# HGRN intra-chunk level scores: later-half queries only, both heads of a pair packed in one PSUM bank, one predicated copy per level

A Trainium2 kernel in raw Bass, reviewed for correctness before it was run.

## The reference

~~~python
import jax, jax.numpy as jnp
from jax import lax
import numpy as np
D_MODEL = 1024
BATCH = 1
SEQ = 512
DEPTH = 2
N_MIXERS = 2
N_HGRN_LAYERS = (DEPTH + 1) // 2
N_ATTN_LAYERS = DEPTH // 2
HGRN_EXPAND = 128
HGRN_HEADS = D_MODEL // HGRN_EXPAND
HGRN_KEY_DIM = HGRN_EXPAND
HGRN_VAL_DIM = D_MODEL // HGRN_HEADS
HGRN_QK_WIDTH = HGRN_HEADS * HGRN_KEY_DIM
HGRN_V_WIDTH = HGRN_HEADS * HGRN_VAL_DIM
HGRN_IN_WIDTH = 2 * HGRN_QK_WIDTH + 2 * HGRN_V_WIDTH
HGRN_CHUNK = 64
ATTN_HEAD_DIM = 128
DILATED_GROUPS = ((128, 1), (512, 4), (2048, 16))
HEADS_PER_GROUP = 4
N_GROUPS = len(DILATED_GROUPS)
ATTN_HEADS = HEADS_PER_GROUP * N_GROUPS
ATTN_WIDTH = ATTN_HEADS * ATTN_HEAD_DIM
ROPE_THETA = 10000.0
D_FF = ((8 * D_MODEL // 3 + 255) // 256) * 256
NORM_EPS = 1e-6
def rmsnorm(x, gain):
    xf = x.astype(jnp.float32)
    y = xf * lax.rsqrt(jnp.mean(xf * xf, axis=-1, keepdims=True) + NORM_EPS)
    return (y * gain.astype(jnp.float32)).astype(x.dtype)
def rope_tables(seq_len):
    inv_freq = 1.0 / (ROPE_THETA ** (jnp.arange(0, ATTN_HEAD_DIM, 2, dtype=jnp.float32) / ATTN_HEAD_DIM))
    pos = jnp.arange(seq_len, dtype=jnp.float32)
    ang = pos[:, None] * inv_freq[None, :]
    return jnp.cos(ang)[:, None, :], jnp.sin(ang)[:, None, :]
def apply_rope(x, cos, sin):
    xf = x.astype(jnp.float32)
    x1, x2 = jnp.split(xf, 2, axis=-1)
    out = jnp.concatenate([x1 * cos - x2 * sin, x2 * cos + x1 * sin], axis=-1)
    return out.astype(x.dtype)
def hgrn2_mixer(u, w_in, lower_bound, out_gain, w_out):
    B, S, _ = u.shape
    H, K, V, C = HGRN_HEADS, HGRN_KEY_DIM, HGRN_VAL_DIM, HGRN_CHUNK
    proj = u @ w_in
    q, f, i, g = jnp.split(proj, [HGRN_QK_WIDTH, 2 * HGRN_QK_WIDTH, 2 * HGRN_QK_WIDTH + HGRN_V_WIDTH], axis=-1)
    lb = lower_bound.astype(jnp.float32)
    forget = lb + (1.0 - lb) * jax.nn.sigmoid(f.astype(jnp.float32))
    key = 1.0 - forget
    log_f = jnp.log(forget)
    query = jax.nn.silu(q.astype(jnp.float32))
    value = i.astype(jnp.float32)
    def to_chunks(t, d):
        return t.reshape(B, S // C, C, H, d).transpose(1, 0, 3, 2, 4)
    xs = (to_chunks(query, K), to_chunks(key, K), to_chunks(value, V), to_chunks(log_f, K))
    causal = jnp.tril(jnp.ones((C, C), dtype=bool))[:, :, None]
    def chunk_step(state, inp):
        qc, kc, vc, gc = inp
        b = jnp.cumsum(gc, axis=2)
        o_inter = jnp.einsum('bhck,bhkv->bhcv', qc * jnp.exp(b), state)
        diff = b[:, :, :, None, :] - b[:, :, None, :, :]
        decay = jnp.exp(jnp.where(causal, diff, -jnp.inf))
        scores = jnp.einsum('bhtk,bhsk,bhtsk->bhts', qc, kc, decay)
        o_intra = jnp.einsum('bhts,bhsv->bhtv', scores, vc)
        b_last = b[:, :, -1, :]
        k_to_end = kc * jnp.exp(b_last[:, :, None, :] - b)
        new_state = jnp.exp(b_last)[..., None] * state + jnp.einsum('bhck,bhcv->bhkv', k_to_end, vc)
        return new_state, o_inter + o_intra
    state0 = jnp.zeros((B, H, K, V), dtype=jnp.float32)
    _, o = lax.scan(chunk_step, state0, xs)
    o = o.transpose(1, 0, 3, 2, 4).reshape(B, S, H, V)
    o = rmsnorm(o, out_gain)
    o = o * jax.nn.silu(g.astype(jnp.float32)).reshape(B, S, H, V)
    return o.reshape(B, S, H * V).astype(u.dtype) @ w_out
def dilated_window_group(q, k, v, window, dilation):
    B, S, Hg, D = q.shape
    span = window // dilation
    L = S // dilation
    nb = -(-L // span)
    Lp = nb * span
    def to_blocks(t):
        t = t.reshape(B, L, dilation, Hg, D).transpose(0, 2, 3, 1, 4)
        t = jnp.pad(t, ((0, 0), (0, 0), (0, 0), (0, Lp - L), (0, 0)))
        return t.reshape(B, dilation, Hg, nb, span, D)
    qb, kb, vb = to_blocks(q), to_blocks(k), to_blocks(v)
    def with_prev(t):
        prev = jnp.pad(t, ((0, 0), (0, 0), (0, 0), (1, 0), (0, 0), (0, 0)))[:, :, :, :-1]
        return jnp.concatenate([prev, t], axis=4)
    kw, vw = with_prev(kb), with_prev(vb)
    scores = jnp.einsum('bdhnqe,bdhnke->bdhnqk', qb, kw, preferred_element_type=jnp.float32) * (D ** -0.5)
    blk = jnp.arange(nb)[:, None, None] * span
    qpos = blk + jnp.arange(span)[None, :, None]
    kpos = blk - span + jnp.arange(2 * span)[None, None, :]
    mask = (kpos <= qpos) & (kpos >= qpos - span) & (kpos >= 0)
    scores = jnp.where(mask, scores, -jnp.inf)
    m = jnp.max(scores, axis=-1, keepdims=True)
    p = jnp.exp(scores - m)
    l = jnp.sum(p, axis=-1, keepdims=True)
    out = jnp.einsum('bdhnqk,bdhnke->bdhnqe', p, vw.astype(jnp.float32)) / l
    lse = (m + jnp.log(l))[..., 0]
    out = out.reshape(B, dilation, Hg, Lp, D)[:, :, :, :L].transpose(0, 3, 1, 2, 4).reshape(B, S, Hg, D)
    lse = lse.reshape(B, dilation, Hg, Lp)[:, :, :, :L].transpose(0, 3, 1, 2).reshape(B, S, Hg)
    return out, lse
def dilated_attention_mixer(u, w_qkv, w_out, cos, sin):
    B, S, _ = u.shape
    qkv = (u @ w_qkv).reshape(B, S, 3, ATTN_HEADS, ATTN_HEAD_DIM)
    q = apply_rope(qkv[:, :, 0], cos, sin)
    k = apply_rope(qkv[:, :, 1], cos, sin)
    v = qkv[:, :, 2]
    outs, lses = [], []
    for gi, (window, dilation) in enumerate(DILATED_GROUPS):
        hs = slice(gi * HEADS_PER_GROUP, (gi + 1) * HEADS_PER_GROUP)
        o_g, lse_g = dilated_window_group(q[:, :, hs], k[:, :, hs], v[:, :, hs], window, dilation)
        outs.append(o_g)
        lses.append(lse_g)
    o = jnp.stack(outs, axis=2)
    lse = jnp.stack(lses, axis=2)
    alpha = jax.nn.softmax(lse, axis=2)
    o = (o * alpha[..., None]).reshape(B, S, ATTN_WIDTH).astype(u.dtype)
    return o @ w_out
def swiglu_ffn(u, w_in, w_down):
    gate, up = jnp.split(u @ w_in, 2, axis=-1)
    return (jax.nn.silu(gate) * up) @ w_down
def first_inputs(seed: int = 0) -> dict:
    key = jax.random.key(seed)
    ks = jax.random.split(key, 13)
    f32 = jnp.float32
    def dense(k, shape, fan_in):
        return jax.random.normal(k, shape, f32) * (fan_in ** -0.5)
    def gain(k, shape):
        return 1.0 + 0.02 * jax.random.normal(k, shape, f32)
    return {
        "x": jax.random.normal(ks[0], (BATCH, SEQ, D_MODEL), f32),
        "norm_mix": gain(ks[1], (DEPTH, D_MODEL)),
        "norm_ffn": gain(ks[2], (DEPTH, D_MODEL)),
        "hgrn_w_in": dense(ks[3], (N_HGRN_LAYERS, D_MODEL, HGRN_IN_WIDTH), D_MODEL),
        "hgrn_lb_logits": 0.5 * jax.random.normal(ks[4], (DEPTH + 1, HGRN_QK_WIDTH), f32),
        "hgrn_out_norm": gain(ks[5], (N_HGRN_LAYERS, HGRN_VAL_DIM)),
        "hgrn_w_out": dense(ks[6], (N_HGRN_LAYERS, HGRN_V_WIDTH, D_MODEL), HGRN_V_WIDTH),
        "attn_w_qkv": dense(ks[7], (N_ATTN_LAYERS, D_MODEL, 3 * ATTN_WIDTH), D_MODEL),
        "attn_w_out": dense(ks[8], (N_ATTN_LAYERS, ATTN_WIDTH, D_MODEL), ATTN_WIDTH),
        "ffn_w_in": dense(ks[9], (DEPTH, D_MODEL, 2 * D_FF), D_MODEL),
        "ffn_w_down": dense(ks[10], (DEPTH, D_FF, D_MODEL), D_FF),
        "final_norm": gain(ks[11], (D_MODEL,)),
    }
def first_block(x, norm_mix, norm_ffn, hgrn_w_in, hgrn_lb_logits, hgrn_out_norm, hgrn_w_out,
              attn_w_qkv, attn_w_out, ffn_w_in, ffn_w_down, final_norm):
    lb_table = jnp.cumsum(jax.nn.softmax(hgrn_lb_logits.astype(jnp.float32), axis=0), axis=0)
    cos, sin = rope_tables(x.shape[1])
    h = x
    for layer in range(DEPTH):
        u = rmsnorm(h, norm_mix[layer])
        if layer % N_MIXERS == 0:
            a = layer // N_MIXERS
            mix = hgrn2_mixer(u, hgrn_w_in[a], lb_table[layer], hgrn_out_norm[a], hgrn_w_out[a])
        else:
            a = layer // N_MIXERS
            mix = dilated_attention_mixer(u, attn_w_qkv[a], attn_w_out[a], cos, sin)
        h = h + mix
        h = h + swiglu_ffn(rmsnorm(h, norm_ffn[layer]), ffn_w_in[layer], ffn_w_down[layer])
    return rmsnorm(h, final_norm)
DEPTH_2 = 1
D_RNN = D_MODEL
RG_HEADS = 4
RG_BLOCK = D_RNN // RG_HEADS
RG_C = 8.0
CONV4_WIDTH = 4
D_CONV = D_MODEL
CONV3_WIDTH = 3
D_FF_2 = ((8 * D_MODEL + 3 * 256 - 1) // (3 * 256)) * 256
PLE_DIM = 256
EPS = 1e-6
IN_SPLITS = (D_RNN, D_RNN, D_CONV, D_CONV, D_CONV, D_MODEL, D_MODEL)
W_IN = sum(IN_SPLITS)
IN_OFFSETS = tuple(int(v) for v in np.cumsum(IN_SPLITS)[:-1])
def rmsnorm_2(x, g):
    xf = x.astype(jnp.float32)
    y = xf * lax.rsqrt(jnp.mean(xf * xf, axis=-1, keepdims=True) + EPS)
    return (y * g.astype(jnp.float32)).astype(x.dtype)
def causal_depthwise_conv(x, w):
    k_w = w.shape[0]
    t = x.shape[1]
    xp = jnp.pad(x, ((0, 0), (k_w - 1, 0), (0, 0)))
    y = xp[:, 0:t] * w[0]
    for k in range(1, k_w):
        y = y + xp[:, k:k + t] * w[k]
    return y
def block_diag_linear(x, w, b):
    bsz, t, _ = x.shape
    xh = x.reshape(bsz, t, RG_HEADS, RG_BLOCK)
    y = jnp.einsum("bthi,hij->bthj", xh, w) + b
    return y.reshape(bsz, t, RG_HEADS * RG_BLOCK)
def rg_lru(x, w_r, b_r, w_i, b_i, lam):
    r = jax.nn.sigmoid(block_diag_linear(x, w_r, b_r).astype(jnp.float32))
    i = jax.nn.sigmoid(block_diag_linear(x, w_i, b_i).astype(jnp.float32))
    log_a = -RG_C * r * jax.nn.softplus(-lam.astype(jnp.float32))
    a = jnp.exp(log_a)
    mult = jnp.sqrt(-jnp.expm1(2.0 * log_a))
    u = mult * (i * x.astype(jnp.float32))
    def step(h, au):
        a_t, u_t = au
        h = a_t * h + u_t
        return h, h
    h0 = jnp.zeros((x.shape[0], x.shape[2]), jnp.float32)
    _, hs = lax.scan(step, h0, (jnp.swapaxes(a, 0, 1), jnp.swapaxes(u, 0, 1)))
    return jnp.swapaxes(hs, 0, 1).astype(x.dtype)
def hybrid_layer(x, p_i, g_mix, w_in, conv4_w, conv4_b, w_rg_r, b_rg_r, w_rg_i, b_rg_i,
                 lru_lambda, conv3_w, w_out, g_ffn, w_gate_up, w_down, g_ple, w_ple_gate, w_ple):
    h = rmsnorm_2(x, g_mix)
    z = h @ w_in
    rnn_x, rnn_y, conv_b, conv_c, conv_x, gate_rnn, gate_conv = jnp.split(z, IN_OFFSETS, axis=-1)
    rnn_x = causal_depthwise_conv(rnn_x, conv4_w) + conv4_b
    y_rnn = jax.nn.gelu(rnn_y) * rg_lru(rnn_x, w_rg_r, b_rg_r, w_rg_i, b_rg_i, lru_lambda)
    y_conv = conv_b * causal_depthwise_conv(conv_c * conv_x, conv3_w)
    merged = jax.nn.sigmoid(gate_rnn) * y_rnn + jax.nn.sigmoid(gate_conv) * y_conv
    x = x + merged @ w_out
    h = rmsnorm_2(x, g_ffn)
    g, u = jnp.split(h @ w_gate_up, 2, axis=-1)
    x = x + (jax.nn.silu(g) * u) @ w_down
    gate = jax.nn.sigmoid(rmsnorm_2(x, g_ple) @ w_ple_gate)
    x = x + gate * (p_i @ w_ple)
    return x
def second_inputs(seed: int = 0) -> dict:
    key = jax.random.key(seed)
    ks = jax.random.split(key, 20)
    def nrm(k, shape, fan_in):
        return jax.random.normal(k, shape, jnp.float32) * (fan_in ** -0.5)
    def gain(k, shape):
        return 1.0 + 0.05 * jax.random.normal(k, shape, jnp.float32)
    def bias(k, shape):
        return 0.02 * jax.random.normal(k, shape, jnp.float32)
    x = jax.random.normal(ks[0], (BATCH, SEQ, D_MODEL), jnp.float32)
    p = jax.random.normal(ks[1], (DEPTH_2, BATCH, SEQ, PLE_DIM), jnp.float32)
    g_mix = gain(ks[2], (DEPTH_2, D_MODEL))
    w_in = nrm(ks[3], (DEPTH_2, D_MODEL, W_IN), D_MODEL)
    conv4_w = nrm(ks[4], (DEPTH_2, CONV4_WIDTH, D_RNN), CONV4_WIDTH)
    conv4_b = bias(ks[5], (DEPTH_2, D_RNN))
    w_rg_r = nrm(ks[6], (DEPTH_2, RG_HEADS, RG_BLOCK, RG_BLOCK), RG_BLOCK)
    b_rg_r = bias(ks[7], (DEPTH_2, RG_HEADS, RG_BLOCK))
    w_rg_i = nrm(ks[8], (DEPTH_2, RG_HEADS, RG_BLOCK, RG_BLOCK), RG_BLOCK)
    b_rg_i = bias(ks[9], (DEPTH_2, RG_HEADS, RG_BLOCK))
    a_c = jax.random.uniform(ks[10], (DEPTH_2, D_RNN), jnp.float32, minval=0.9, maxval=0.999)
    a0 = a_c ** (1.0 / RG_C)
    lru_lambda = jnp.log(a0) - jnp.log1p(-a0)
    conv3_w = nrm(ks[11], (DEPTH_2, CONV3_WIDTH, D_CONV), CONV3_WIDTH)
    w_out = nrm(ks[12], (DEPTH_2, D_MODEL, D_MODEL), D_MODEL)
    g_ffn = gain(ks[13], (DEPTH_2, D_MODEL))
    w_gate_up = nrm(ks[14], (DEPTH_2, D_MODEL, 2 * D_FF_2), D_MODEL)
    w_down = nrm(ks[15], (DEPTH_2, D_FF_2, D_MODEL), D_FF_2)
    g_ple = gain(ks[16], (DEPTH_2, D_MODEL))
    w_ple_gate = nrm(ks[17], (DEPTH_2, D_MODEL, D_MODEL), D_MODEL)
    w_ple = nrm(ks[18], (DEPTH_2, PLE_DIM, D_MODEL), PLE_DIM)
    g_final = gain(ks[19], (D_MODEL,))
    return {"x": x, "p": p, "g_mix": g_mix, "w_in": w_in, "conv4_w": conv4_w,
            "conv4_b": conv4_b, "w_rg_r": w_rg_r, "b_rg_r": b_rg_r, "w_rg_i": w_rg_i,
            "b_rg_i": b_rg_i, "lru_lambda": lru_lambda, "conv3_w": conv3_w, "w_out": w_out,
            "g_ffn": g_ffn, "w_gate_up": w_gate_up, "w_down": w_down, "g_ple": g_ple,
            "w_ple_gate": w_ple_gate, "w_ple": w_ple, "g_final": g_final}
def second_block(x, p, g_mix, w_in, conv4_w, conv4_b, w_rg_r, b_rg_r, w_rg_i, b_rg_i,
              lru_lambda, conv3_w, w_out, g_ffn, w_gate_up, w_down, g_ple, w_ple_gate,
              w_ple, g_final):
    for i in range(DEPTH_2):
        x = hybrid_layer(x, p[i], g_mix[i], w_in[i], conv4_w[i], conv4_b[i], w_rg_r[i],
                         b_rg_r[i], w_rg_i[i], b_rg_i[i], lru_lambda[i], conv3_w[i], w_out[i],
                         g_ffn[i], w_gate_up[i], w_down[i], g_ple[i], w_ple_gate[i], w_ple[i])
    return rmsnorm_2(x, g_final)
def setup_inputs(seed=0):
    out = dict(first_inputs(seed))
    for name, value in second_inputs(seed + 1).items():
        if name != "x":
            out[name + "_2"] = value
    return out
def reference(
    x, norm_mix, norm_ffn, hgrn_w_in, hgrn_lb_logits, hgrn_out_norm, hgrn_w_out, attn_w_qkv,
    attn_w_out, ffn_w_in, ffn_w_down, final_norm, p_2, g_mix_2, w_in_2, conv4_w_2, conv4_b_2,
    w_rg_r_2, b_rg_r_2, w_rg_i_2, b_rg_i_2, lru_lambda_2, conv3_w_2, w_out_2, g_ffn_2,
    w_gate_up_2, w_down_2, g_ple_2, w_ple_gate_2, w_ple_2, g_final_2,
):
    x = first_block(
        x, norm_mix, norm_ffn, hgrn_w_in, hgrn_lb_logits, hgrn_out_norm, hgrn_w_out, attn_w_qkv,
        attn_w_out, ffn_w_in, ffn_w_down, final_norm,
    )
    return second_block(
        x, p_2, g_mix_2, w_in_2, conv4_w_2, conv4_b_2, w_rg_r_2, b_rg_r_2, w_rg_i_2, b_rg_i_2,
        lru_lambda_2, conv3_w_2, w_out_2, g_ffn_2, w_gate_up_2, w_down_2, g_ple_2, w_ple_gate_2,
        w_ple_2, g_final_2,
    )
_drawn_inputs = setup_inputs
def setup_inputs(seed=0):
    import zlib
    import numpy as np
    out = dict(_drawn_inputs(seed))
    spreads = {}
    factors = {'hgrn_out_norm': 3.08,
     'b_rg_r_2': 61.482,
     'b_rg_i_2': 32.893,
     'g_ple_2': 7.301,
     'norm_ffn': 3.586,
     'attn_w_qkv': 3.229,
     'attn_w_out': 3.226}
    for name, (base, spread) in spreads.items():
        noise = np.random.default_rng([zlib.crc32(name.encode()), seed]).standard_normal(out[name].shape)
        drawn = base * np.exp(spread * noise) if base else spread * noise
        out[name] = __import__('jax').numpy.asarray(drawn.astype(out[name].dtype))
    for name, factor in factors.items():
        out[name] = (out[name] * factor).astype(out[name].dtype)
    return out
~~~

## The kernel before

This version passed the check below.

Parts that the change does not touch are left out, as marked.

~~~python
from contextlib import ExitStack
import numpy as np
import concourse.bass as bass
from concourse import mybir
F32 = mybir.dt.float32
F32R = mybir.dt.float32r
U8 = mybir.dt.uint8
ALU = mybir.AluOpType
ACT = mybir.ActivationFunctionType
AX_X = mybir.AxisListType.X
P = 128
S = 512
DM = 1024
KC = DM // P
DFF = 2816
FT = DFF // P
TT = S // P
HG = 8
AH = 12
GH = 4
PLE = 256
PANEL = 2048
HALF = PANEL // KC
LEVELS = (64, 32, 16, 8, 4, 2, 1)
EPS = 1e-6
ATT_SCALE = 128 ** -0.5
MASKED = -1e30
RG_C = 8.0
V_NORM = 0
V_LB = V_NORM + 9 * KC
V_HG = V_LB + 3 * KC
V_C4W = V_HG + 1
V_C4B = V_C4W + 4 * KC
V_BR = V_C4B + KC
V_BI = V_BR + KC
V_LAM = V_BI + KC
V_C3W = V_LAM + KC
V_ALL = V_C3W + 3 * KC
# ... lines 39 to 62 left out
GAIN = [V_NORM + KC * m for m in range(5)] + [V_NORM + KC * (m + 1) for m in range(5, 8)]
TWIN = 4
OUT_SPLIT = 6
PAN = panel_plan()
GRP = group_plan()
PAIRS = HG // 2
STEPS = len(LEVELS) + 1
# ... lines 70 to 75 left out
MIX = mixer_order()
HOUT = len(MIX)
# ... lines 78 to 103 left out
FIRST_CUTS = (0, 2, 4, KC)
def build(nc, wall, x_t, p_t, vecs_d, ident_d, cs_d, lmask_d, amask_d, sel_d, out_t):
    with ExitStack() as ctx:
        UNIT = 4 * S
        def sb(name, shape, dt=F32):
            return ctx.enter_context(nc.sbuf_tensor(name, shape, dt))
        def sem(name):
            return ctx.enter_context(nc.semaphore(name))
# ... lines 112 to 124 left out
        ones = sb("ones", [P, P])
        ident = sb("ident", [P, P])
        vecs = sb("vecs", [P, V_ALL])
        eps = sb("eps", [P, 1])
        lb = sb("lb", [P, 6, KC])
        spl = sb("spl", [P, 6, KC])
        lmask = sb("lmask", [P, len(LEVELS) + 1, P], U8)
        amask = sb("amask", [P, 4, P])
        sel = sb("sel", [GH, GH, P])
        mst = sb("mst", [P, AH, TT])
        lst = sb("lst", [P, AH, TT])
        cols = sb("cols", [P, 8, TT])
        k_endt, state = (t[:, 0:3 * P].rearrange("p (c d) -> p c d", d=P) for t in (ssq, ssq2))
        sb("pad", [P, 16])
        region["u"] = (nc.sbuf_base + 31) // 32 * 32
        sb("region_u", [P, 2 * KC * S])
        region["a"] = (nc.sbuf_base + 31) // 32 * 32
        sb("region_a", [P, 2 * FT * S])
        def place(name, where, unit, shape, dt=F32):
            return nc.alloc_sbuf_tensor_at(name, shape, dt, offset=region[where] + int(unit * UNIT))
        u_hi = place("u_hi", "u", 0, [P, KC, S], F32R)
        u_lo = place("u_lo", "u", KC, [P, KC, S], F32R)
        act_hi = place("act_hi", "a", 0, [P, FT, S], F32R)
        act_lo = place("act_lo", "a", FT, [P, FT, S], F32R)
        o_hi = place("o_hi", "a", 0, [P, HG, S], F32R)
        forget = place("forget", "a", 6, [P, 2 * S])
        o_lo = place("o_lo", "a", 8, [P, HG, S], F32R)
        query = place("query", "a", 14, [P, 2 * S])
        q_dec = [place(f"q_dec{e}", "a", 16 + 2 * e, [P, 2 * S]) for e in range(2)]
        key = [place(f"key{e}", "a", 20 + 2 * e, [P, 2 * S]) for e in range(2)]
        decay = [place(f"decay{e}", "a", 24 + 2 * e, [P, 2 * S]) for e in range(2)]
        val = place("val", "a", 28, [P, TT, DM])
        gate = place("gate", "a", 36, [P, 4, S])
        scores = [place(f"scores{n}", "a", 40 + n, [P, S]) for n in range(4)]
        lmask_f = place("lmask_f", "a", 41, [P, len(LEVELS) + 1, P])
        aqk = place("aqk", "a", 0, [P, 2 * AH, S])
        av = place("av", "a", 24, [P, 3, TT, S])
        o_raw = place("o_raw", "a", 0, [P, AH, S])
        ao_hi = place("ao_hi", "a", 12, [P, AH, S], F32R)
        ao_lo = place("ao_lo", "a", 24, [P, AH, S], F32R)
        cs = place("cs", "a", 36, [P, 2, S])
        rot = place("rot", "a", 38, [P, 2, S])
        s_ab = [place("s_a", "a", 40, [P, TT, P]), place("s_b", "a", 41, [P, TT, P])]
        pt_a = place("pt_a", "a", 42, [P, TT, P])
        pt_b = place("pt_b", "a", 43, [P, TT, P])
        mrow = place("mrow", "a", 12, [GH, 3, S])
        lrow = place("lrow", "a", 12, [GH, 3, S])
        erow = place("erow", "a", 36, [GH, 3, S])
        trow = place("trow", "a", 39, [GH, S])
        x4 = place("x4", "a", 0, [P, KC, S])
        x4_hi = place("x4_hi", "a", 8, [P, KC, S], F32R)
        x4_lo = place("x4_lo", "a", 16, [P, KC, S], F32R)
        rr = place("rr", "a", 24, [P, KC, S])
        cc = place("cc", "a", 32, [P, KC, S])
        m2 = place("m2", "a", 8, [P, KC, S])
        m_hi = place("m_hi", "a", 8, [P, KC, S], F32R)
        m_lo = place("m_lo", "a", 16, [P, KC, S], F32R)
        asq = place("asq", "a", 40, [P, 2, S])
        gel = place("gel", "a", 42, [P, 2, S])
        side = place("side", "a", 0, [P, KC, S])
        sgate = place("sgate", "a", 8, [P, KC, S])
        sq8 = place("sq8", "a", 16, [P, KC, S])
        p_hi = place("p_hi", "ssq2", 0, [P, 2, S], F32R)
        p_lo = place("p_lo", "un", 0, [P, 2, S], F32R)
        PB = [ctx.enter_context(nc.psum_tensor(f"bank{i}", [P, S], F32)) for i in range(8)]
        MS = PB[4]
        def pair(g):
            return PB[2 * (g % 2)], PB[2 * (g % 2) + 1]
        def token_bank(n_th, t):
            return PB[6 + t] if n_th == 0 and t < 2 else PB[t]
        raw_loaded = [sem("raw_loaded0"), sem("raw_loaded1")]
        x_loaded = [sem(f"x_loaded{j}") for j in range(KC // 2)]
# ... lines 197 to 238 left out
        fsig_ready = sem("fsig_ready")
        lev_done = sem("lev_done")
        lev_free = sem("lev_free")
        qdec_ready = sem("qdec_ready")
        kend_ready = sem("kend_ready")
# ... lines 244 to 297 left out
        sgate_ready = sem("sgate_ready")
        gate_done = sem("gate_done")
        side_done = sem("side_done")
        gained = sem("gained")
        last_half = sem("last_half")
        rstd_out = sem("rstd_out")
        out_ready = sem("out_ready")
        out_ready_pool = sem("out_ready_pool")
        def wait_apart(eng, s, value):
            eng.wait_ge(s, value)
            eng.sem_inc(waits_apart, 1)
        def vec(first, j):
            return vecs[:, first + j:first + j + 1]
        def vec_i(first, i, step, s):
            return vecs[:, bass.ds(i * step + (first + s), 1)]
        def span_of(l):
            return 1 << (l - 1)
        def decay_at(p, l):
            m = span_of(l)
            if m == 1:
                return forget[:]
            at = 2 * S - 4 * S // m
            return decay[p % 2][:, at:at + 2 * S // m]
        def halves_of(t, l):
            m = span_of(l)
            b = t.rearrange("p (n c) -> p n c", c=2 * m)
            return b[:, :, 0:m], b[:, :, m:2 * m]
        def ends_of(p, l):
            t = decay_at(p, l).rearrange("p (n two) -> p n two", two=2)
            to = [P, S // span_of(l), span_of(l)]
            return t[:, :, 0:1].to_broadcast(to), t[:, :, 1:2].to_broadcast(to)
        def tail_bank(hd):
            return PB[5] if hd == HG - 1 else PB[7]
        def root_bank(hd):
            return PB[6] if hd == HG - 1 else MS
        def root_of(hd):
            return rstd if hd == HG - 1 else rstd2
        def keys_turned(hd):
            t = decay[0][:, 0:3 * P].rearrange("p (c d) -> p c d", d=P)
            return t if hd == HG - 1 else k_endt
        def states_of(hd):
            t = decay[0][:, S:S + 3 * P].rearrange("p (c d) -> p c d", d=P)
            return t if hd == HG - 1 else state
        def score_bank(hd):
            return PB[5] if hd < GH else PB[5 + hd % 2]
        def turn_bank(hd):
            return PB[7] if hd < GH or hd % 2 == 0 else MS
        def weigh_bank(hd):
            return PB[7] if hd < GH else PB[(4, 5, 6, 7, 2, 3, 2, 3)[hd - GH]]
        def factor_bank(hd):
            return PB[(5, 6, 7, 4)[hd % 4]]
        def scores_of(hd):
            return s_ab[0 if hd < GH else hd % 2]
        def turned_scores(hd):
            return pt_a[:] if hd < GH else aqk[:, AH + hd, :].rearrange("p (n c) -> p n c", c=P)
        def rows_of(bank, g):
            src = bank[0:GH, :]
            return src.rearrange("p (r a) -> p r a", r=TT) if g else src
        def row_out(t, g):
# ... lines 357 to 359 left out
        def rx_banks(t):
            return [PB[n] for n in ((0, 1), (2, 3), (6, 7), (4, 5))[t]]
        block = ctx.enter_context(nc.Block())
        @block.sync
        def _(sp):
# ... lines 365 to 387 left out
            sp.dma_start(raw[:, 1, :], wall[MIX[1]]).then_inc(raw_loaded[1], 16)
            sp.dma_start(ident[:], ident_d).then_inc(const_loaded, 16)
            sp.dma_start(amask[:], amask_d).then_inc(const_loaded, 16)
            sp.dma_start(lmask_f[:], lmask_d).then_inc(const_loaded, 16)
# ... lines 392 to 414 left out
        def _(pool):
# ... lines 416 to 439 left out
            def decays(p):
                pool.wait_ge(forget_ready, p + 1)
                if p > 1:
                    pool.wait_ge(states_ready, 2 * p - 2)
                for l in range(2, STEPS + 1):
                    if l > 2:
                        pool.wait_ge(decay_made, (STEPS - 1) * p + l - 2)
                    t = decay_at(p, l - 1).rearrange("p (n two) -> p n two", two=2)
                    nc.gpsimd.tensor_tensor(decay_at(p, l), t[:, :, 0], t[:, :, 1], ALU.mult).then_inc(decay_made, 1)
            def fold_keys(p, l):
                pool.wait_ge(lev_done, 2 * STEPS * p + 2 * l + 2)
                if l > 1:
                    pool.wait_ge(decay_made, (STEPS - 1) * p + l - 1)
                low = halves_of(key[p % 2], l)[0]
                nc.gpsimd.tensor_tensor(low, low, ends_of(p, l)[1], ALU.mult).then_inc(kend_ready, 1)
            nc.gpsimd.memset(ones[:], 1.0).then_inc(consts_ready, 1)
# ... lines 456 to 493 left out
        def _(act):
# ... lines 495 to 678 left out
            def halves(g, t):
                for c in range(2):
                    bank = pair(GRP[f"a{g}"] + t)[c]
                    act.wait_ge(qk_ready, 4 * g + t)
                    af(rot[0:64, c, :], bank[64:128, :], ACT.Copy)
                    af(rot[64:128, c, :], bank[0:64, :], ACT.Copy).then_inc(rot_ready, 1)
            def values(g, c):
                act.wait_ge(tok_done, TT * (2 + g) + c + 1)
# ... lines 687 to 824 left out
            for q in range(4):
                act.wait_ge(side_done, q + 1)
                for c in range(2):
                    ins = af(side[:, 2 * q + c, :], pair(GRP["ple"] + q)[c][:], ACT.Copy)
                    if q == 0 and c == 0:
                        act.wait_ge(group_free, GRP["ple"] + 2)
                ins.then_inc(group_free, 1)
# ... lines 832 to 849 left out
            af(rstd[:], rstd[:], ACT.Exp, scale=-0.5).then_inc(rstd_out, 1)
        @block.vector
        def _(dve):
            ch = Chain(dve, dve_chain)
            tt, ts, stt = nc.vector.tensor_tensor, nc.vector.tensor_scalar, nc.vector.scalar_tensor_tensor
            cp = nc.vector.tensor_copy
            def lower(m, j):
                dve.wait_ge(uhi_ready, KC * m + j + 1)
# ... lines 858 to 927 left out
            ch.link(tt(lb[:, 3, :], lb[:, 3, :], lb[:, 2, :], ALU.add))
            ch.link(nc.vector.reciprocal(lb[:, 4, :], lb[:, 3, :]))
            ch.link(tt(lb[:, 0, :], lb[:, 0, :], lb[:, 4, :], ALU.mult))
            ch.link(ts(lb[:, 1, :], lb[:, 0, :], -1.0, 1.0, ALU.mult, ALU.add))
# ... lines 932 to 938 left out
            def forget_in(p):
                dve.wait_ge(panel_done, at_f(p) + 1)
                if p:
                    dve.wait_ge(kend_ready, (STEPS - 1) * (p - 1) + 1)
                    dve.wait_ge(decay_made, (STEPS - 1) * (p - 1) + 1)
                both_scaled(at_f(p), forget, fin_ready, p)
            def forgets(p):
# ... lines 946 to 949 left out
                ins.then_inc(forget_ready, 1)
            def keys(p):
                dve.wait_ge(forget_ready, p + 1)
                if p > 1:
                    dve.wait_ge(ket_done, 2 * p - 2)
                ts(key[p % 2][:], forget[:], -1.0, 1.0, ALU.mult, ALU.add).then_inc(key_ready, 1)
            def query_in(p):
                dve.wait_ge(panel_done, at_q(p) + 1)
                if p:
                    dve.wait_ge(lev_done, 2 * STEPS * (p - 1) + 2)
                both_scaled(at_q(p), query, qin_ready, p)
            def first_decay(p):
                dve.wait_ge(query_ready, p + 1)
                if p > 1:
                    dve.wait_ge(o_done, 2 * p - 2)
                tt(q_dec[p % 2][:], query[:], forget[:], ALU.mult).then_inc(qdec_ready, 1)
            def fold_queries(p, l):
                dve.wait_ge(lev_done, 2 * STEPS * p + 2 * l + 2)
                dve.wait_ge(qdec_ready, STEPS * p + l)
                if l > 1:
                    dve.wait_ge(decay_made, (STEPS - 1) * p + l - 1)
                high = halves_of(q_dec[p % 2], l)[1]
                tt(high, high, ends_of(p, l)[0], ALU.mult).then_inc(qdec_ready, 1)
            def gate_in(p):
                n = at_g(p)
                dve.wait_ge(panel_done, n + 1)
                both_scaled(n, gate[:, 2 * p % 4:2 * p % 4 + 2, :].rearrange("p c s -> p (c s)"), gin_ready, p)
            def take_level(p, l, a):
                n = 2 * STEPS * p + 2 * l + a
                dve.wait_ge(lev_done, n + 1)
                bank = PB[5 + a][:].rearrange("p (n c) -> p n c", c=P)
                s3 = scores[(2 * p + a) % 4][:].rearrange("p (n c) -> p n c", c=P)
                if l == 0:
                    ins = tt(s3, bank, ident[:].rearrange("p (n c) -> p n c", n=1).to_broadcast([P, TT, P]), ALU.mult)
                else:
                    k = LEVELS.index(span_of(l))
                    dve.wait_ge(lev_free, n - 1)
                    ins = nc.vector.copy_predicated(s3, lmask[:, k:k + 1, :].to_broadcast([P, TT, P]), bank)
                ins.then_inc(lev_free, 1)
            def chunk_states(hd):
                bank, to = tail_bank(hd), states_of(hd)
                ends = decay_at(hd // 2, STEPS)[:, (hd % 2) * TT:(hd % 2 + 1) * TT]
                dve.wait_ge(kv_done, hd + 1)
                dve.wait_ge(decay_made, (STEPS - 1) * (hd // 2 + 1))
                if hd:
                    dve.wait_ge(o_done, hd)
                ch.link(cp(to[:, 0, :], bank[:, 0:P]))
                for c in range(1, 3):
                    ins = stt(to[:, c, :], to[:, c - 1, :], ends[:, c:c + 1], bank[:, c * P:(c + 1) * P],
                              ALU.mult, ALU.add)
                    if c == 1:
                        ch.link(ins)
                ins.then_inc(states_ready, 1)
            def head_scaled(hd):
                dve.wait_ge(orstd_ready, hd + 1)
                stt(un[:, 0, :], tail_bank(hd)[:], vec(V_HG, 0), root_of(hd)[:], ALU.mult, ALU.mult).then_inc(on_ready, 1)
            def head_gated(hd):
                dve.wait_ge(on_ready, hd + 1)
                dve.wait_ge(gate_ready, hd // 2 + 1)
                ch.link(tt(un[:, 1, :], un[:, 0, :], gate[:, hd % 4, :], ALU.mult))
                ch.link(cp(o_hi[:, hd, :], un[:, 1, :]))
                tt(o_lo[:, hd, :], un[:, 1, :], o_hi[:, hd, :].bitcast(F32), ALU.subtract).then_inc(oh_ready, 1)
            def tail(hd, step):
                if step == 1:
                    chunk_states(hd)
                elif step == 3:
                    head_scaled(hd)
            forget_in(0)
            query_in(0)
            forgets(0)
            keys(0)
            first_decay(0)
            dve.wait_ge(lam_exp, 1)
            ch.link(ts(spl[:, 2, :], spl[:, 1, :], 2.0, None, ALU.add))
            ch.link(nc.vector.reciprocal(spl[:, 3, :], spl[:, 2, :]))
            ch.link(tt(spl[:, 1, :], spl[:, 1, :], spl[:, 3, :], ALU.mult))
            ch.link(tt(spl[:, 2, :], spl[:, 1, :], spl[:, 1, :], ALU.mult))
            ch.link(ts(spl[:, 3, :], spl[:, 2, :], 1.0 / 19, 1.0 / 17, ALU.mult, ALU.add))
            for k in (15, 13, 11, 9, 7, 5, 3, 1):
                ch.link(tt(spl[:, 3, :], spl[:, 3, :], spl[:, 2, :], ALU.mult))
                ch.link(ts(spl[:, 3, :], spl[:, 3, :], 1.0 / k, None, ALU.add))
            ch.link(tt(spl[:, 3, :], spl[:, 3, :], spl[:, 1, :], ALU.mult))
            ch.link(stt(spl[:, 0, :], spl[:, 3, :], 2.0, spl[:, 0, :], ALU.mult, ALU.add))
            ch.link(ts(spl[:, 0, :], spl[:, 0, :], RG_C, None, ALU.mult))
            ts(spl[:, 4, :], spl[:, 0, :], -1.0, None, ALU.mult)
            ts(spl[:, 5, :], spl[:, 0, :], -2.0, None, ALU.mult)
            dve.wait_ge(const_loaded, 64)
            cp(lmask[:], lmask_f[:]).then_inc(masks_ready, 1)
            dve.wait_ge(masks_ready, 1)
            for p in range(PAIRS):
                for l in range(STEPS):
                    if p and l == 0:
                        gate_in(p - 1)
                    take_level(p, l, 0)
                    take_level(p, l, 1)
                    if l:
                        fold_queries(p, l)
                    if l == 4 and p:
                        head_gated(2 * p - 2)
                    if l == 0 and p > 1:
                        head_gated(2 * p - 3)
                    if p < PAIRS - 1:
                        if l == 2:
                            forget_in(p + 1)
                        elif l == 3:
                            forgets(p + 1)
                        elif l == 5:
                            keys(p + 1)
                            query_in(p + 1)
                        elif l == 7:
                            first_decay(p + 1)
                    if p:
                        tail(2 * p - 2 + l // 4, l % 4)
            head_gated(HG - 3)
            gate_in(PAIRS - 1)
            chunk_states(HG - 2)
            chunk_states(HG - 1)
            for hd in (HG - 2, HG - 1):
                head_scaled(hd)
                head_gated(hd)
            residual(PAN["hgrn_out"], GRP["hgrn_out"], 1, 0, 1)
            ffn(0, 1, 1)
            def rotate(g, t):
                grp = GRP[f"a{g}"] + t
                for c in range(2):
# ... lines 1075 to 1082 left out
            def spread(k, n=TT):
                return amask[:, k:k + 1, :].to_broadcast([P, n, P])
            def maxima(hd):
                r = 4 * (hd % 2)
                s_h = scores_of(hd)
                dve.wait_ge(s_done, hd + 1)
                bank = score_bank(hd)[:].rearrange("p (n c) -> p n c", c=P)
                ch.step(tt(s_h[:], bank, spread(0 if hd < 2 * GH else 2), ALU.add))
                if hd < GH:
                    prev = PB[6][:, P:S].rearrange("p (n c) -> p n c", c=P)
                    ch.step(tt(s_ab[1][:, 1:TT, :], prev, spread(1, TT - 1), ALU.add))
                ch.settle()
                ch.step(nc.vector.tensor_reduce(cols[:, r, :], s_h[:], AX_X, ALU.max))
                if hd < GH:
                    ch.link(nc.vector.tensor_reduce(cols[:, r + 3, 1:TT], s_ab[1][:, 1:TT, :], AX_X, ALU.max))
                    ch.step(tt(cols[:, r, 1:TT], cols[:, r, 1:TT], cols[:, r + 3, 1:TT], ALU.max))
                ch.settle()
# ... lines 1100 to 1134 left out
            for g in range(3):
                ch.step(ts(row_out(mrow, g), rows_of(PB[5 + g], g), ATT_SCALE, None, ALU.mult))
            ch.settle()
            dve.sem_inc(mrow_ready, 1)
# ... lines 1139 to 1148 left out
            for g in range(3):
                tt(row_out(lrow, g), rows_of(PB[5 + g], g), row_out(erow, g), ALU.mult).then_inc(lrow_ready, 1)
            dve.wait_ge(lrow_ready, 3)
            ch.link(tt(trow[:], lrow[:, 0, :], lrow[:, 1, :], ALU.add))
# ... lines 1153 to 1173 left out
            ch.link(tt(sq[:, 0, :], rstd2[:], rstd2[:], ALU.mult))
            tt(sq[:, 0, :], sq[:, 0, :], PB[5][:], ALU.mult).then_inc(t5_ready, 1)
            dve.wait_ge(r5_ready, 1)
            ch.link(tt(rstd[:], rstd[:], rstd2[:], ALU.mult))
# ... lines 1178 to 1307 left out
        def _(pe):
            def mm(out, lhsT, rhs, start=True, stop=True):
                return nc.tensor.matmul(out, lhsT, rhs, start=start, stop=stop, skip_group_check=True)
            def at(c, i, step):
                return c if i is None else i * step + c
            def panel(p, g, x_hi, x_lo, i=None, pstep=2, gstep=2, ks=tuple(range(KC)), first=True, last=True,
                      inputs=None, m=None, banks=None, norm_at=None, half_done=None):
                s, nk = p % 2, len(ks)
                banks = banks or pair(g)
                w = [t[:, s, :].rearrange("p (k c) -> p k c", c=HALF) for t in (w_hi, w_lo)]
                pe.wait_ge(hi_ready, at(p + 1, i, pstep))
                if first:
                    pe.wait_ge(group_free, at(g + 1, i, gstep))
                for n, k in enumerate(ks):
                    if m is not None and n == nk // 2 and norm_at is None:
                        norm(m)
                    if inputs is not None:
                        pe.wait_ge(inputs[0], inputs[1] + k + 1)
                    for c in range(2):
                        mm(banks[c][:], w[0][:, n, c * P:(c + 1) * P], x_hi[:, k, :], first and n == 0, False)
                        mm(banks[c][:], w[0][:, n, c * P:(c + 1) * P], x_lo[:, k, :], False, False)
                if norm_at is not None:
                    norm(m)
                pe.wait_ge(lo_ready, at(p + 1, i, pstep))
                for c in range(2):
                    for n, k in enumerate(ks):
                        ins = mm(banks[c][:], w[1][:, n, c * P:(c + 1) * P], x_hi[:, k, :], False,
                                 last and n == nk - 1)
                    if c == 0 and half_done is not None:
                        ins.then_inc(half_done, 1)
                ins.then_inc(panel_done, 1)
            def first_panel():
                w = [t[:, 0, :].rearrange("p (k c) -> p k c", c=HALF) for t in (w_hi, w_lo)]
                pe.wait_ge(group_free, 1)
                for k in range(KC):
                    if k in FIRST_CUTS:
                        pe.wait_ge(first_hi, FIRST_CUTS.index(k) + 1)
                    pe.wait_ge(u_ready, k + 1)
                    for c in range(2):
                        mm(pair(0)[c][:], w[0][:, k, c * P:(c + 1) * P], u_hi[:, k, :], k == 0, False)
                        mm(pair(0)[c][:], w[0][:, k, c * P:(c + 1) * P], u_lo[:, k, :], False, False)
                pe.wait_ge(lo_ready, 1)
                for c in range(2):
                    for k in range(KC):
                        ins = mm(pair(0)[c][:], w[1][:, k, c * P:(c + 1) * P], u_hi[:, k, :], False, k == KC - 1)
                ins.then_inc(panel_done, 1)
            def project(name, n, x_hi, x_lo, m=None):
# ... lines 1355 to 1374 left out
            def by_tokens(p0, g, n_th, tile_of, beside=None):
                for s in range(2):
# ... lines 1377 to 1380 left out
                    for t in range(TT):
                        if s == 0 and t % 2 == 0 and (n_th or t):
                            pe.wait_ge(group_free, g + t // 2 + 1)
                        for n in range(4):
                            k = 4 * s + n
                            for a, (x, v) in enumerate(((u_hi, w[0]), (u_lo, w[0]), (u_hi, w[1]))):
                                ins = mm(token_bank(n_th, t)[:], tile_of(x[:, k, :], t), v[:, n, :], k == 0 and a == 0,
                                         k == KC - 1 and a == 2)
                        if s:
                            ins.then_inc(tok_done, 1)
                        if (s, t) == (0, TT - 1):
                            ins.then_inc(panel_done, 1)
                        elif t == TT - 1:
                            pe.wait_ge(tok_done, TT * (n_th + 1))
                            pe.sem_inc(panel_done, 1)
                        if beside:
                            beside(s, t)
            def norm(m):
                if m == 7:
                    pe.wait_ge(sum_added, SQ0[m] + KC - 2)
                    mm(MS[:], ones[:], ssq[:], True, False)
                    for j in (KC - 2, KC - 1):
                        pe.wait_ge(sq_ready, SQ0[m] + j + 1)
                        ins = mm(MS[:], ones[:], sq8[:, j, :], False, j == KC - 1)
                    ins.then_inc(ms_ready, 1)
                    return
                pe.wait_ge(sum_added, SQ0[m] + (2 * KC if m == TWIN else KC))
                ins = mm(MS[:], ones[:], ssq[:])
                if m == TWIN:
                    ins = mm(PB[5][:], ones[:], ssq2[:])
                if m in (0, 2):
                    for t in range(TT):
                        ins = mm(PB[5][:, t:t + 1], near(ssq, t), ones[:, 0:1])
                if m == 2:
                    for t in range(TT):
                        ins = mm(PB[5][:, TT + t:TT + t + 1], far(ssq, t), ones[:, 0:1])
                ins.then_inc(ms_ready, 1)
            def near(t, n):
                return t[:, n * P:(n + 1) * P]
            def far(t, n):
# ... lines 1421 to 1426 left out
            for _ in range(34):
                ins = mm(PB[7][:, 0:P], ones[:], ones[:])
            first_panel()
            panel(1, 1, u_hi, u_lo, m=0, norm_at=KC)
            for t in range(2):
                by_tokens(2 + 2 * t, 2 + 2 * t, t, near)
            def k_step(n, k, x_hi, x_lo):
                w = [t[:, n % 2, :].rearrange("p (k c) -> p k c", c=HALF) for t in (w_hi, w_lo)]
                if k == 0:
                    pe.wait_ge(lo_ready, n + 1)
                    pe.wait_ge(group_free, n + 1)
                for c in range(2):
                    for a, (v, x) in enumerate(((w[0], x_hi), (w[0], x_lo), (w[1], x_hi))):
                        ins = mm(pair(n)[c][:], v[:, k, c * P:(c + 1) * P], x[:, k, :], k == 0 and a == 0,
                                 k == KC - 1 and a == 2)
                if k == KC - 1:
                    ins.then_inc(panel_done, 1)
            def out_step(n, k):
                pe.wait_ge(oh_ready, k + 1)
                k_step(n, k, o_hi, o_lo)
            def level(p, l, a):
                n = 2 * STEPS * p + 2 * l + a
                q = query if l == 0 else q_dec[p % 2]
                if a == 0 and l == 0:
                    pe.wait_ge(query_ready, p + 1)
                    pe.wait_ge(key_ready, p + 1)
                elif a == 0:
                    pe.wait_ge(qdec_ready, STEPS * p + l)
                    if l > 1:
                        pe.wait_ge(kend_ready, (STEPS - 1) * p + l - 1)
                if n >= 2:
                    pe.wait_ge(lev_free, n - 1)
                for c in range(TT * a, TT * a + TT):
                    ins = mm(near(PB[5 + a], c - TT * a), near(key[p % 2], c), near(q, c))
                ins.then_inc(lev_done, 1)
            def keys_by_token(hd):
                pe.wait_ge(kend_ready, (STEPS - 1) * (hd // 2 + 1))
                if hd:
                    pe.wait_ge(on_ready, hd if hd < HG - 1 else hd - 1)
                for c in range(TT - 1):
                    ins = nc.tensor.transpose(near(tail_bank(hd), c), near(key[hd // 2 % 2], TT * (hd % 2) + c), ident[:])
                ins.then_inc(ket_done, 1)
            def chunk_states(hd):
                pe.wait_ge(ket_ready, hd + 1)
                for c in range(TT - 1):
                    ins = mm(near(tail_bank(hd), c), keys_turned(hd)[:, c, :], near(val[:, c, :], hd))
                ins.then_inc(kv_done, 1)
            def outputs(hd):
                pe.wait_ge(states_ready, hd + 1)
                pe.wait_ge(qdec_ready, STEPS * (hd // 2 + 1))
                pe.wait_ge(lev_free, 2 * STEPS * (hd // 2 + 1))
                bank = tail_bank(hd)
                for c in range(TT):
                    ins = mm(near(bank, c), near(val[:, c, :], hd), near(scores[hd % 4], c), True, c == 0)
                    if c:
                        ins = mm(near(bank, c), states_of(hd)[:, c - 1, :], near(q_dec[hd // 2 % 2], TT * (hd % 2) + c),
                                 False, True)
                ins.then_inc(o_done, 1)
            def mean_squares(hd):
                pe.wait_ge(osq_ready, hd + 1)
                if hd:
                    pe.wait_ge(orstd_ready, hd if hd < HG - 1 else hd - 1)
                mm(root_bank(hd)[:], ones[:], sq[:, hd % 2, :]).then_inc(oms_done, 1)
            def tail(hd, step):
                if step == 0:
                    keys_by_token(hd)
                elif step == 1:
                    chunk_states(hd)
                elif step == 2:
                    outputs(hd)
                else:
                    mean_squares(hd)
            pe.wait_ge(const_loaded, 64)
            for p in range(PAIRS):
                for l in range(STEPS):
                    level(p, l, 0)
                    level(p, l, 1)
# ... lines 1504 to 1532 left out
            def score(hd):
                tile_of = far if hd >= GH else near
                pe.wait_ge(qk_ready, 4 * (hd // GH + 1))
                if hd:
                    pe.wait_ge(max_ready, hd if hd <= GH else hd - 1)
                q, k = aqk[:, hd, :], aqk[:, AH + hd, :]
                for n in range(TT):
                    ins = mm(near(score_bank(hd), n), tile_of(q, n), tile_of(k, n))
                    if hd < GH and n:
                        ins = mm(near(PB[6], n), near(q, n), near(k, n - 1))
                ins.then_inc(s_done, 1)
            def turn(hd):
                pe.wait_ge(p_ready, hd + 1)
                if 0 < hd <= GH:
                    pe.wait_ge(oraw_ready, hd)
                elif hd:
                    pe.wait_ge(pt_ready, hd - 1)
                for n in range(TT):
                    ins = nc.tensor.transpose(near(turn_bank(hd), n), scores_of(hd)[:, n, :], ident[:])
                    if hd < GH and n:
                        ins = nc.tensor.transpose(near(MS, n), s_ab[1][:, n, :], ident[:])
                ins.then_inc(pt_done, 1)
            def weigh(hd):
                g, c = hd // GH, (hd % GH) * P
                bank = weigh_bank(hd)
                pe.wait_ge(v_ready, g + 1)
                pe.wait_ge(pt_ready, hd + 1)
                for n in range(TT):
                    ins = mm(near(bank, n), av[:, g, n, c:c + P], turned_scores(hd)[:, n, :], True, g > 0 or n == 0)
                    if g == 0 and n:
                        ins = mm(near(bank, n), av[:, g, n - 1, c:c + P], pt_b[:, n, :], False, True)
                ins.then_inc(pv_done, 1)
            def rows(src, done):
                for g in range(3):
                    for n in range(TT):
                        ins = nc.tensor.transpose(PB[5 + g][0:GH, n * P:(n + 1) * P],
                                                  src[:, GH * g:GH * (g + 1), n], ident[:])
                ins.then_inc(done, 1)
            def factor(hd):
# ... lines 1572 to 1574 left out
                else:
                    pe.wait_ge(prod_ready, hd - 3)
                mm(factor_bank(hd)[:], sel[:, hd % GH, :], erow[:, hd // GH, :]).then_inc(fac_done, 1)
            project("a0", 4, u_hi, u_lo, 2)
            by_tokens(PAN["a0"] + 4, GRP["a0"] + 4, 2, near)
            for t in range(4):
                panel(PAN["a1"] + t, GRP["a1"] + t, u_hi, u_lo)
# ... lines 1582 to 1592 left out
            def beside_v1(s, t):
                if (s, t) == (0, 3):
                    turn(7)
                    score(8)
                    score(9)
                elif (s, t) == (1, 1):
                    turn(8)
                elif (s, t) == (1, 2):
                    turn(9)
                    score(10)
                    score(11)
            def beside_v2(s, t):
                if (s, t) == (0, 0):
                    pe.wait_ge(max_ready, AH)
                    pe.wait_ge(pt_ready, 9)
                    rows(mst, mrows_done)
                elif (s, t) == (0, 2):
                    pe.wait_ge(mrow_ready, 1)
                    turn(10)
# ... lines 1612 to 1750 left out
def kernel(**inputs):
# ... lines 1752 to 1761 left out
    args = [nc.dram_tensor(k, a.shape, mybir.dt.from_np(a.dtype), kind="ExternalInput").ap()
            for k, a in arrays.items()]
    out = nc.dram_tensor("out_t", (DM, S), F32, kind="ExternalOutput").ap()
# ... lines 1765 to 1768 left out
~~~

## The change

At each level above zero, only queries in the later half of a block meet keys in its earlier half. The matmuls therefore stream just those 64 query columns per chunk. The eight chunks of a head pair then fill a single 512-column bank, which alternates between PB[5] and PB[6] by level parity, and one `copy_predicated` merges a level for both heads. The query fold now runs ahead of that copy, so the tensor engine can start the next level while the vector engine drains the current one.

~~~diff
--- before.py
+++ after.py
@@ -155,8 +155,9 @@
         decay = [place(f"decay{e}", "a", 24 + 2 * e, [P, 2 * S]) for e in range(2)]
         val = place("val", "a", 28, [P, TT, DM])
         gate = place("gate", "a", 36, [P, 4, S])
         scores = [place(f"scores{n}", "a", 40 + n, [P, S]) for n in range(4)]
+        scores_of_pair = [place(f"score_pair{e}", "a", 40 + 2 * e, [P, 2 * S]) for e in range(2)]
         lmask_f = place("lmask_f", "a", 41, [P, len(LEVELS) + 1, P])
         aqk = place("aqk", "a", 0, [P, 2 * AH, S])
         av = place("av", "a", 24, [P, 3, TT, S])
         o_raw = place("o_raw", "a", 0, [P, AH, S])
@@ -321,8 +322,17 @@
         def halves_of(t, l):
             m = span_of(l)
             b = t.rearrange("p (n c) -> p n c", c=2 * m)
             return b[:, :, 0:m], b[:, :, m:2 * m]
+        def later_half(t, l):
+            m = span_of(l)
+            return t.rearrange("p (a n c) -> p a n c", a=2 * TT, c=2 * m)[:, :, :, m:2 * m]
+        def level_mask(l):
+            m = span_of(l)
+            t = lmask[:, LEVELS.index(m), :].rearrange("p (a n c) -> p a n c", a=1, c=2 * m)[:, :, :, m:2 * m]
+            return t.to_broadcast([P, 2 * TT, P // (2 * m), m])
+        def level_bank(l):
+            return PB[5 + l % 2]
         def ends_of(p, l):
             t = decay_at(p, l).rearrange("p (n two) -> p n two", two=2)
             to = [P, S // span_of(l), span_of(l)]
             return t[:, :, 0:1].to_broadcast(to), t[:, :, 1:2].to_broadcast(to)
@@ -973,20 +983,22 @@
             def gate_in(p):
                 n = at_g(p)
                 dve.wait_ge(panel_done, n + 1)
                 both_scaled(n, gate[:, 2 * p % 4:2 * p % 4 + 2, :].rearrange("p c s -> p (c s)"), gin_ready, p)
-            def take_level(p, l, a):
-                n = 2 * STEPS * p + 2 * l + a
+            def take_products(p, a):
+                n = 2 * STEPS * p + a
                 dve.wait_ge(lev_done, n + 1)
                 bank = PB[5 + a][:].rearrange("p (n c) -> p n c", c=P)
                 s3 = scores[(2 * p + a) % 4][:].rearrange("p (n c) -> p n c", c=P)
-                if l == 0:
-                    ins = tt(s3, bank, ident[:].rearrange("p (n c) -> p n c", n=1).to_broadcast([P, TT, P]), ALU.mult)
-                else:
-                    k = LEVELS.index(span_of(l))
-                    dve.wait_ge(lev_free, n - 1)
-                    ins = nc.vector.copy_predicated(s3, lmask[:, k:k + 1, :].to_broadcast([P, TT, P]), bank)
-                ins.then_inc(lev_free, 1)
+                tt(s3, bank, ident[:].rearrange("p (n c) -> p n c", n=1).to_broadcast([P, TT, P]), ALU.mult)\
+                    .then_inc(lev_free, 1)
+            def take_level(p, l):
+                n = 2 * STEPS * p + 2 * l
+                dve.wait_ge(lev_done, n + 2)
+                dve.wait_ge(lev_free, n)
+                bank = level_bank(l)[:].rearrange("p (a n c) -> p a n c", a=2 * TT, c=span_of(l))
+                nc.vector.copy_predicated(later_half(scores_of_pair[p % 2][:], l), level_mask(l), bank)\
+                    .then_inc(lev_free, 2)
             def chunk_states(hd):
                 bank, to = tail_bank(hd), states_of(hd)
                 ends = decay_at(hd // 2, STEPS)[:, (hd % 2) * TT:(hd % 2 + 1) * TT]
                 dve.wait_ge(kv_done, hd + 1)
@@ -1039,12 +1051,14 @@
             for p in range(PAIRS):
                 for l in range(STEPS):
                     if p and l == 0:
                         gate_in(p - 1)
-                    take_level(p, l, 0)
-                    take_level(p, l, 1)
-                    if l:
+                    if l == 0:
+                        take_products(p, 0)
+                        take_products(p, 1)
+                    else:
                         fold_queries(p, l)
+                        take_level(p, l)
                     if l == 4 and p:
                         head_gated(2 * p - 2)
                     if l == 0 and p > 1:
                         head_gated(2 * p - 3)
@@ -1453,12 +1467,19 @@
                 elif a == 0:
                     pe.wait_ge(qdec_ready, STEPS * p + l)
                     if l > 1:
                         pe.wait_ge(kend_ready, (STEPS - 1) * p + l - 1)
-                if n >= 2:
-                    pe.wait_ge(lev_free, n - 1)
+                if a == 0:
+                    if l == 0 and p or l == 1:
+                        pe.wait_ge(lev_free, 2 * STEPS * p + 2 * l)
+                    elif l > 2:
+                        pe.wait_ge(lev_free, 2 * STEPS * p + 2 * l - 2)
                 for c in range(TT * a, TT * a + TT):
-                    ins = mm(near(PB[5 + a], c - TT * a), near(key[p % 2], c), near(q, c))
+                    if l == 0:
+                        ins = mm(near(PB[5 + a], c - TT * a), near(key[p % 2], c), near(q, c))
+                    else:
+                        ins = mm(level_bank(l)[:, c * P // 2:(c + 1) * P // 2], near(key[p % 2], c),
+                                 halves_of(near(q, c), l)[1])
                 ins.then_inc(lev_done, 1)
             def keys_by_token(hd):
                 pe.wait_ge(kend_ready, (STEPS - 1) * (hd // 2 + 1))
                 if hd:
~~~

## The check

The check is the build for the chip, then a run in the instruction-level simulator with its race detector on. The run must end, and the outputs must be finite and agree with the reference within bounds. The ways it can end:

A. it passes
B. a data race: two accesses to the same memory (SBUF, PSUM or DRAM) that nothing orders, a PSUM bank conflict among them
C. a semaphore race: a wait that different increments can meet, or an increment or clear that is not ordered with a wait and can change what the wait sees
D. deadlock or hang: instructions wait on each other for ever, whether the build finds the cycle, the simulator stops, or the run times out
E. NaN or inf turns up in an output or on the way
F. wrong values: finite, but they differ from the reference by more than the check allows
G. a read of memory that was never written or still holds another tile's data, or an access out of bounds
H. the build refuses the kernel: no space, an operand or instruction that the hardware rules do not allow, or a check of the builder such as low-precision accumulation
I. the chip stops the program with an error

## The review, before the run

**PSUM banks PB[5] and PB[6].** Level 0 still writes PB[5+a]. Level l ≥ 1 writes `level_bank(l)`, so odd levels use PB[6] and even levels use PB[5].
- Level 1 waits for `lev_free` ≥ 16p+2, so both level-0 reads are finished. Level 2 has no wait, but its bank's last reader is `take_products(p, 0)`, which PE already waited for at level 1.
- Level l > 2 waits for 16p+2l-2. Levels 0 to l-2 contribute 2+2(l-2) = 2l-2, so that bank's previous reader is done.
- Level 0 of the next pair waits for 16p, which covers everything earlier. While DVE reads level l ≥ 1, PE can at most be writing level l+1, in the other bank.
- The wait under `if a == 0` also covers a=1, which follows it on PE.

**Counts.** `lev_done` is unchanged at one per `level` call. `lev_free` gets 1+1+7·2 = 16 = 2·STEPS per pair. `outputs` still waits for `2 * STEPS * (hd // 2 + 1)`, which is exact. DVE's own wait, `lev_free` ≥ 16p+2l, orders successive writes to the same scores.

**Reuse after the loop.** `keys_by_token(7)` writes PB[5]. It waits for `on_ready` ≥ 6, which is `head_scaled(5)`, issued on DVE after `take_level(3, 7)`. The old code relied on the same DVE order. `mean_squares(7)` on PB[6] follows `outputs(7)`, which needs `lev_free` 64.

**Deadlock.** `fold_queries` now precedes `take_level`. Both need the same `lev_done` value, and the fold needs no `lev_free`. PE's `lev_free` waits need `take_level(l)` only at level l+2, in the next pair or, for the last pair, in `outputs` after the loop. No cycle appears.

**q_dec and key.** Each fold still waits for `lev_done` 16p+2l+2, so both heads' matmuls have read the operands. The next level still waits for `qdec_ready` and `kend_ready`.

**scores.** `scores_of_pair[e]` starts at unit 40+2e and spans two units, exactly `scores[2e]` and `scores[2e+1]`. Level 0 writes all 1024 columns, with zeros off the diagonal, before any partial update. Reuse two pairs later is protected by `first_decay`'s wait for `o_done` 2p-2. The overlap with `lmask_f` is closed by `masks_ready`.

**Shapes.** For m = 1…64:
- `later_half` gives [128, 8, 64/m, m].
- The bank view has 512 = 8·(64/m)·m columns.
- The mask goes from [128, 1, 64/m, m] to the same shape by broadcast.
- At m=64 the middle dimension is 1; at m=1 the last is 1. All three operands agree, with three free dimensions at most.
- The odd start byte of the U8 mask at m=1 is legal for a one-byte type.

**Matmul layout.** Output columns c·64…c·64+63 hold chunk c's later-half queries in block order, which matches (a, n, c) in the copy. Each matmul is its own `start=True` group. Clearing written-bits over the bank, as the Trainium skill's PSUM page describes, leaves neighbouring data intact.

**Numerics.** The kept dot products are unchanged. Columns no longer copied are early-half queries, which have no valid pair at that level. A query/key pair's own level always has the query in the later half.

**Least trust.** Two builder questions remain. `.then_inc(lev_free, 2)` is a compute increment above 1, while the skill's main page lists compute semaphores as incrementing by 1; no visible line has a precedent. The matmul also takes a [128, 64/m, m] moving operand against a [128, 64] output. The element counts agree at 64, so only a literal shape check would object. The API takes an explicit increment value, so acceptance is likely in both cases.

Chances: A 76%, B 5%, C 3%, D 2%, E 1%, F 3%, G 1%, H 8%, I 1%.

Forecast: A.

## The result

The version read memory that it had not written, or went out of bounds.

~~~text
RuntimeError: Attempt to read data for sbuf tensor scores0_65 (id: 48) accessed memory that's potentially conflicting with
  - score_pair0_69 (line 144, 
~~~

## The repair

A later version passed the same check. Against the failing version:

~~~diff
--- before.py
+++ after.py
@@ -149,20 +149,20 @@
         o_hi = place("o_hi", "a", 0, [P, HG, S], F32R)
         forget = place("forget", "a", 6, [P, 2 * S])
         o_lo = place("o_lo", "a", 8, [P, HG, S], F32R)
         query = place("query", "a", 14, [P, 2 * S])
         q_dec = [place(f"q_dec{e}", "a", 16 + 2 * e, [P, 2 * S]) for e in range(2)]
         key = [place(f"key{e}", "a", 20 + 2 * e, [P, 2 * S]) for e in range(2)]
         decay = [place(f"decay{e}", "a", 24 + 2 * e, [P, 2 * S]) for e in range(2)]
         val = place("val", "a", 28, [P, TT, DM])
         gate = place("gate", "a", 36, [P, 4, S])
-        scores = [place(f"scores{n}", "a", 40 + n, [P, S]) for n in range(4)]
         scores_of_pair = [place(f"score_pair{e}", "a", 40 + 2 * e, [P, 2 * S]) for e in range(2)]
+        scores = [scores_of_pair[n // 2][:, (n % 2) * S:(n % 2 + 1) * S] for n in range(4)]
         lmask_f = place("lmask_f", "a", 41, [P, len(LEVELS) + 1, P])
         aqk = place("aqk", "a", 0, [P, 2 * AH, S])
         av = place("av", "a", 24, [P, 3, TT, S])
         o_raw = place("o_raw", "a", 0, [P, AH, S])
         ao_hi = place("ao_hi", "a", 12, [P, AH, S], F32R)
         ao_lo = place("ao_lo", "a", 24, [P, AH, S], F32R)
         cs = place("cs", "a", 36, [P, 2, S])
         rot = place("rot", "a", 38, [P, 2, S])
         s_ab = [place("s_a", "a", 40, [P, TT, P]), place("s_b", "a", 41, [P, TT, P])]
~~~

## Why

**The fault.** The change gives the same bytes a second tensor name and then uses both names in one chain of write, write, read. `scores[n]` is placed at unit `40 + n` with `[P, S]`. The added `scores_of_pair[e]` is placed at unit `40 + 2 * e` with `[P, 2 * S]`. One unit is `4 * S` bytes, or S fp32 columns, so score_pair0 covers exactly scores0 and scores1.

**The order of events for head 0.**
1. `take_products(0, 0)` writes all 512 columns of scores0 through `scores[(2 * p + a) % 4]`.
2. `take_level(0, l)` for l = 1 to 7 writes through `later_half(scores_of_pair[p % 2][:], l)`, so these writes belong to score_pair0. Their spans are m = 1, 2, …, 64. Together the later halves cover columns 1 to 127 of every 128-column chunk; only column 0 is never in a later half.
3. `outputs(0)` on the tensor engine waits for `lev_free` ≥ 16, so every level is finished. It then reads `near(scores[hd % 4], c)`, which is scores0.

As the message reads, the simulator refuses a read of bytes that another tensor was the last to take over. At step 3 most of scores0's columns were last addressed through score_pair0. This matches the message: the read is "for sbuf tensor scores0_65" and the conflict is with "score_pair0_69". The "line 144" in it is the `return nc.alloc_sbuf_tensor_at(...)` inside `place`, counted back from the hunk headers, so it points at the allocation.

Before the change, all three steps went through `scores`. An older overlapping placement, `lmask_f` at unit 41 over scores1 and scores2, passed. There, in the printed code, the later owner rewrites its bytes before they are read, and `lmask_f` is not read again.

**The repair.** The old `place(f"scores{n}", ...)` line is removed. `scores` becomes a list of slices of `scores_of_pair`: `scores_of_pair[n // 2][:, (n % 2) * S:(n % 2 + 1) * S]`. Slice n starts at the same byte as before. Every write and read of the level scores in the printed code now carries one tensor's name, so no foreign owner comes between them. Both lines are the repair; the diff holds nothing unrelated.

No address, wait, count or instruction order changes. The repair therefore corrects the declaration and not the data flow. It does not switch the check off, since reads of the scores are still judged, now under the name that writes them. Because the diff touches nothing else and the later version passed, the rest of the change passed with it: the half-width matmuls, the four-dimensional copy, the bank alternation and `.then_inc(lev_free, 2)`.

**Not settled.** The message is cut off and does not name the reading instruction. `outputs` is the only read through `scores` in the printed code, and head 0 is its first use of scores0, but some lines are left out. Whether `copy_predicated` counts as reading its old destination is not shown either. The message names scores0 as the tensor being read, so that was not what was reported.

## On a chip

By the code, the objection is to the names and not to the data: both names resolve to the same bytes, and `lev_free` orders the vector engine's writes before the tensor engine's read. The Trainium skill's SBUF page describes an operand as a start address with steps and counts, which leaves no place for a tensor name. No chip run is shown.

## The review in hindsight

The review looked straight at the two names and stopped at addresses: "`scores_of_pair[e]` starts at unit 40+2e and spans two units, exactly `scores[2e]` and `scores[2e+1]`." It took an exact overlap as proof of safety. The unchecked assumption was that the check judges bytes by address and order alone, although case G names a read of memory that "still holds another tile's data".

Asking which name each access uses would have shown it. `take_products` writes `scores[...]`, `take_level` writes `scores_of_pair[...]`, and `outputs`, which the diff does not touch, reads `scores[hd % 4]` again. The review did trace these bytes ("Level 0 writes all 1024 columns … before any partial update") but never followed them to the reader under its own name. It gave G 1%.

Its least-trusted places, the increment of 2 and the moving operand's shape, were kept in the later version, which passed. Its account of counts, banks and layout was not contradicted by that run.

## What to carry to other kernels

When a change places a second tensor over the bytes of a live one, list every access to those bytes together with the tensor it names. Writing through A, then through B, then reading through A can be refused by a simulator that tracks owners, even with identical addresses and complete semaphores. If two views of the same live data are wanted, allocate once and make the others slices of that allocation. For other overlapping placements, check that each new owner writes before it reads, that the old name is not read again until its bytes are rewritten through it, and, separately, that semaphores order the accesses.
